# A change to a kernel

A Trainium2 kernel in raw Bass for eight cores. Each change is traced through the code before it is run; then its result is given, and at the end why.

## The inputs

From the reference program:

~~~python
D_MODEL = 1024
BATCH = 16
SEQ = 2048
DEPTH = 2
DEC_BATCH = 128
DEC_SEQ = 8
PAST_LEN = 16384
PAGE_SIZE = 128
N_HEADS = 8
N_KV_HEADS = 2
HEAD_DIM = 64
GQA_GROUP = N_HEADS // N_KV_HEADS
ATTN_WIDTH = N_HEADS * HEAD_DIM
KV_WIDTH = N_KV_HEADS * HEAD_DIM
POOL_WINDOWS = (2, 4, 8, 16)
POOL_WIDTH = D_MODEL - ATTN_WIDTH
POOL_GROUP = POOL_WIDTH // len(POOL_WINDOWS)
POOL_HIST = max(POOL_WINDOWS) - 1
MIX_WIDTH = ATTN_WIDTH + POOL_WIDTH
IN_WIDTH = ATTN_WIDTH + 2 * KV_WIDTH + POOL_WIDTH
WINDOW = 128
BLOCK = WINDOW
ROT_DIM = HEAD_DIM // 4
ROPE_THETA = 500000.0
D_FF = 4 * D_MODEL
N_META = 16
RMS_EPS = 1e-5
kernel_name = "hymba_pool_swa_sink_hybrid_step"
def setup_inputs(seed: int = 0) -> dict:
    key = jax.random.key(seed)
    ks = jax.random.split(key, 17)
    n = lambda k, s, sc=1.0: jax.random.normal(k, s, jnp.float32) * sc
    return {
        "x_prompt": n(ks[0], (BATCH, SEQ, D_MODEL)),
        "x_sample": n(ks[1], (DEC_BATCH, DEC_SEQ, D_MODEL)),
        "cache_k": n(ks[2], (DEPTH, DEC_BATCH, WINDOW, N_KV_HEADS, HEAD_DIM)),
        "cache_v": n(ks[3], (DEPTH, DEC_BATCH, WINDOW, N_KV_HEADS, HEAD_DIM)),
        "state_pool": n(ks[4], (DEPTH, DEC_BATCH, POOL_HIST, POOL_WIDTH)),
        "meta_tokens": n(ks[5], (N_META, D_MODEL)),
        "ln1": 1.0 + n(ks[6], (DEPTH, D_MODEL), 0.02),
        "w_in": n(ks[7], (DEPTH, D_MODEL, IN_WIDTH), D_MODEL ** -0.5),
        "attn_sinks": n(ks[8], (DEPTH, N_HEADS), 0.5),
        "pool_w": n(ks[9], (DEPTH, len(POOL_WINDOWS), POOL_GROUP, POOL_GROUP), POOL_GROUP ** -0.5),
        "pool_scale": 1.0 + n(ks[10], (DEPTH, POOL_WIDTH), 0.1),
        "w_out": n(ks[11], (DEPTH, MIX_WIDTH, D_MODEL), MIX_WIDTH ** -0.5),
        "ln2": 1.0 + n(ks[12], (DEPTH, D_MODEL), 0.02),
        "w_up": n(ks[13], (DEPTH, D_MODEL, D_FF), D_MODEL ** -0.5),
        "w_down": n(ks[14], (DEPTH, D_FF, D_MODEL), D_FF ** -0.5),
        "ln_f": 1.0 + n(ks[15], (D_MODEL,), 0.02),
    }
~~~

## The kernel

This version passes the check below. Parts that the changes do not touch are left out, as marked.

~~~python
import contextlib
import numpy as np
import ml_dtypes
import concourse.bass as bass
import concourse.mybir as mybir
from concourse.bass_utils import run_bass_kernel_spmd
F32 = mybir.dt.float32
BF16 = mybir.dt.bfloat16
AF = mybir.ActivationFunctionType
ALU = mybir.AluOpType
AX = mybir.AxisListType
D = 1024
L = 2
NCORES = 8
SEQ = 2048
PAST = 16384
NEG = -30000.0
SCALE = 0.125
EPS = 1e-5
WINS = (2, 4, 8, 16)
NT = 34
NPIECE = 8
NSLOT = 9
MACROS = [
    [[0, 1], [2, 3, 4, 5], [6, 7, 8, 9], [10, 33, 11, 12]] + [list(range(a, a + 4)) for a in range(13, 33, 4)],
    [[1, 2, 3], [4, 5, 6, 7], [8, 9, 10, 11], [12, 33, 13, 14]] + [list(range(a, a + 4)) for a in range(15, 31, 4)] + [[31, 32]],
]
class Buf:
    def __init__(self, name):
        self.name = name
        self.writers = []
        self.gen_base = []
        self.readers = []
        self.sem = None
        self.cnt = 0
        self.excl = False
class Op:
    __slots__ = ("eng", "fn", "deps", "dma", "ndma", "sembuf", "tok", "epoch", "has_dep", "idx", "cost", "start", "end", "cls")
DEFAULT_COST = {"pe": 0.6, "act": 0.5, "dve": 0.5, "pool": 0.3, "sp": 0.1}
class Sched:
    def __init__(self):
        self.ops = []
        self.epoch = 0
        self.cls = 0
    def op(self, eng, fn, reads=(), writes=(), pwrites=(), dma=0, sembuf=None, cost=None, nbytes=0, after=()):
        o = Op()
        o.eng, o.fn, o.dma, o.ndma, o.sembuf = eng, fn, bool(dma), dma, sembuf
        o.epoch, o.cls = self.epoch, self.cls
        o.has_dep = False
        o.tok = None
        o.idx = len(self.ops)
        o.cost = (cost if cost is not None else DEFAULT_COST[eng], nbytes)
        deps = set(after)
        for b in reads:
# ... lines 55 to 81 left out
def _skip_edge(od, o):
    return od.eng == "pe" and o.eng == "pe" and not od.dma and not o.dma
ENGS = ("pe", "act", "dve", "pool", "sp")
DMA_BW = {"pool": 260e3, "sp": 150e3, "act": 150e3}
DMA_LAT = {"pool": 3.0, "sp": 5.0, "act": 5.0}
HOP_LAT = 0.35
SELF_LAT = 0.06
# ... lines 89 to 138 left out
def lower(nc, sched, stack, final_bufs):
# ... lines 140 to 148 left out
    def newsem(name):
        nsem[0] += 1
        return stack.enter_context(nc.semaphore(name))
    for e in ENGS:
        for idx in order[e]:
# ... lines 154 to 157 left out
                    b.sem = newsem("d_" + b.name)
                b.cnt += 16 * o.ndma
                o.tok = (b.sem, b.cnt)
            elif o.has_dep:
                key = (o.eng, o.epoch)
                if key not in esem:
                    esem[key] = newsem("e_%s_%d" % key)
                    ecnt[key] = 0
                ecnt[key] += 1
                o.tok = (esem[key], ecnt[key])
    finals = [(b.sem, b.cnt) for b in final_bufs if b.sem is not None]
    def emit(engname, eng):
        seen = {}
        for idx in order[engname]:
            o = ops[idx]
            waits = {}
            for d in o.deps:
# ... lines 175 to 178 left out
                k = id(s)
                if k not in waits or waits[k][1] < v:
                    waits[k] = (s, v)
            for k, (s, v) in waits.items():
# ... lines 183 to 187 left out
            if o.dma:
                assert len(r) == o.ndma, (len(r), o.ndma)
                for ins in r:
                    ins.then_inc(o.tok[0], 16)
            elif o.tok is not None:
                r.then_inc(o.tok[0], 1)
        if engname == "sp":
            for s, v in finals:
                eng.wait_ge(s, v)
    with nc.Block() as block:
        block.tensor(lambda e: emit("pe", e))
        block.scalar(lambda e: emit("act", e))
        block.vector(lambda e: emit("dve", e))
        block.gpsimd(lambda e: emit("pool", e))
        block.sync(lambda e: emit("sp", e))
    return nsem[0]
def _bf(a):
    return np.asarray(a, dtype=np.float32).astype(ml_dtypes.bfloat16)
def make_consts():
    c = {}
    c["ident"] = _bf(np.eye(128))
    i = np.arange(128)[:, None]
    j = np.arange(128)[None, :]
    masks = np.full((7, 128, 256), NEG, np.float32)
    prev_ok = j >= i
    own_ok = j <= i
    masks[0, :, :128][prev_ok] = 0
    masks[0, :, 128:][own_ok] = 0
    masks[1, :, :128][prev_ok & (j >= 112)] = 0
    masks[1, :, 128:][own_ok] = 0
    masks[2, :, 128:][own_ok & (j >= 112)] = 0
    r = np.arange(128)
    jj = r // 32
    ii = r % 8
    for T in range(4):
        m = masks[3 + T]
        m[:, :128][np.arange(128)[None, :] >= ii[:, None]] = 0
        ks = np.arange(128) // 8
        ki = np.arange(128) % 8
        ok = (ks[None, :] == (4 * T + jj)[:, None]) & (ki[None, :] <= ii[:, None])
        m[:, 128:][ok] = 0
    c["masks"] = _bf(masks.transpose(1, 0, 2))
    B = np.zeros((28, 128, 128), np.float32)
    tp = np.arange(128)[:, None]
    t = np.arange(128)[None, :]
    for g, w in enumerate(WINS):
        own = ((t - tp >= 0) & (t - tp < w)).astype(np.float32) / w - (tp == t)
        B[0 + g] = own
        prv = ((t + 128 - tp > 0) & (t + 128 - tp < w)).astype(np.float32) / w
# ... lines 237 to 245 left out
        B[16 + g] = so
        for hh in range(2):
            hb = np.zeros((128, 128), np.float32)
            rows = np.arange(120)
            sr, rr = rows // 15, rows % 15
            ok = ((sr[:, None] + 8 * hh) == s_) & (rr[:, None] >= 16 + i_ - w)
            hb[:120] = ok.astype(np.float32) / w
            B[20 + 2 * g + hh] = hb
    c["bmat"] = _bf(B.transpose(1, 0, 2))
    inv = (np.float32(500000.0) ** (-np.arange(0, 16, 2, dtype=np.float32) / np.float32(16))).astype(np.float32)
    rope = np.zeros((128, 18, 32), np.float32)
    for ti in range(18):
        if ti == 0:
# ... lines 259 to 264 left out
        cs_, sn_ = np.cos(ang).astype(np.float32), np.sin(ang).astype(np.float32)
        rope[:, ti, 0:8] = cs_
        rope[:, ti, 8:16] = cs_
        rope[:, ti, 16:24] = -sn_
        rope[:, ti, 24:32] = sn_
    c["rope"] = rope
    return c
class Banks:
    def __init__(self, free):
        self.free = list(free)
    def take(self, n):
        if len(self.free) < n:
            return None
        got, self.free = self.free[:n], self.free[n:]
        return got
    def take_adjacent(self):
        for a in self.free:
            for b in self.free:
                if b == a + 1:
                    self.free.remove(a)
                    self.free.remove(b)
                    return [a, b]
        return None
    def give(self, *banks):
        self.free.extend(banks)
def build_program():
    nc = bass.Bass("TRN2", target_bir_lowering=False)
    dt_in = lambda n, s, d=F32: nc.dram_tensor(n, list(s), d, kind="ExternalInput").ap()
    dt_out = lambda n, s: nc.dram_tensor(n, list(s), F32, kind="ExternalOutput").ap()
    dt_tmp = lambda n, s, d: nc.dram_tensor(n, list(s), d, kind="Internal").ap()
    x_p = dt_in("x_p", [2, SEQ, D])
    x_s = dt_in("x_s", [128, D])
    meta = dt_in("meta", [16, D])
# ... lines 298 to 327 left out
    S = Sched()
    stack = contextlib.ExitStack()
    allbufs = []
    def sb(name, shape, dt=F32):
        t = stack.enter_context(nc.sbuf_tensor("s_" + name, list(shape), dt))
        b = Buf(name)
        allbufs.append(b)
        return t, b
    def sbn(name, n, shape, dt=F32):
        ts, bs = [], []
        for i in range(n):
            t, b = sb("%s%d" % (name, i), shape, dt)
            ts.append(t)
            bs.append(b)
        return ts, bs
    h_t, h_b = sbn("h", NSLOT, [128, D])
    xn2T_t, _ = sbn("xn2T", 2, [128, 8, 512], BF16)
    xn2T_b = [[Buf("xn2T_%d_%d" % (q, j)) for j in range(4)] for q in range(2)]
    wup_t, wup_b = sbn("wup", 2, [128, 8, 512], BF16)
    wdn_t, wdn_b = sbn("wdn", 2, [128, 4, D], BF16)
    aT_t, aT_b = sbn("aT", 2, [128, 4, 512], BF16)
    r_t, r_b = sbn("relu", 1, [128, 512])
    win_t, _ = sb("win", [128, 8, 1280], BF16)
    win_b = [Buf("winA"), Buf("winB")]
    allbufs.extend(win_b)
    wout_t, wout_b = sb("wout", [128, 8, D], BF16)
    fold_b = [Buf("fold%d" % g) for g in range(4)]
    pw_t, pw_b = sb("pw", [128, 4, 128], BF16)
    ident_t, ident_b = sb("ident", [128, 128], BF16)
    masks_t, masks_b = sb("masks", [128, 7, 256], BF16)
    bmat_t, bmat_b = sb("bmat", [128, 20, 128], BF16)
    smasks_b, sbmat_b = Buf("smasks"), Buf("sbmat")
    allbufs.extend([smasks_b, sbmat_b])
    rope_t, rope_b = sb("rope", [128, 18, 32])
    lnf_t, lnf_b = sb("lnf", [128, D])
    g_t, g_b = sbn("gbc", 2, [128, D])
    pscale_t, pscale_b = sb("pscale", [128, L * 4])
    sinkb_t, sinkb_b = sb("sinkb", [128, L * 8])
    sinkc_t, sinkc_b = sb("sinkc", [128, L * 2])
    eps_t, eps_b = sb("eps", [128, 1])
    xhat_t, xhat_b = sbn("xhat", 2, [128, D], BF16)
    xnT_t, xnT_b = sbn("xnT", 2, [128, 8, 128], BF16)
    qk_t, qk_b = sbn("qk", 2, [128, 640], BF16)
    rt_t, rt_b = sbn("ropet", 2, [128, 10, 16])
    vu_t, vu_b = sbn("vu", 6, [128, 640], BF16)
    kT_t, kT_b = sbn("kT", 5, [128, 2, 128], BF16)
    kTs_t, kTs_b = sb("kTs", [64, 2, 128], BF16)
    qT_t, qT_b = sbn("qT", 2, [128, 4, 128], BF16)
    qTs_t, qTs_b = sb("qTs", [64, 8, 128], BF16)
    P_t, _ = sbn("P", 2, [128, 8, 256], BF16)
    PT_t, _ = sbn("PT", 2, [128, 8, 2, 128], BF16)
    a_t, _ = sb("a", [128, 512], BF16)
    mix_t, mix_b = sbn("mixT", 2, [128, 8, 128], BF16)
    kvf_t, kvf_b = sb("kvf", [128, 256])
    st_t, _ = sbn("stat", 2, [128, 64])
    st_g = [[[Buf("statg%d_%d_%d" % (i, g, k)) for k in range(3)] for g in range(2)] for i in range(2)]
    stn_t, stn_b = sbn("statn", 8, [128, 4])
    sts_t, _ = sbn("stats", 4, [128, 8])
    sts_b = [[Buf("stats%d_%d" % (i, k)) for k in range(3)] for i in range(4)]
    P_bg = [[Buf("Pg%d_%d" % (i, g)) for g in range(2)] for i in range(2)]
    PT_bg = [[Buf("PTg%d_%d" % (i, g)) for g in range(2)] for i in range(2)]
    a_bg = [Buf("ag%d" % g) for g in range(2)]
    kc_b = [Buf("kc%d" % i) for i in range(2)]
    vc_b = [Buf("vc%d" % i) for i in range(2)]
    allbufs.extend(kc_b + vc_b)
    uf_t, uf_b = sb("uf", [128, 512])
    ps_all = stack.enter_context(nc.psum_tensor("ps_all", [128, 8, 512], F32))
    ps_t = [ps_all[:, i, :] for i in range(8)]
    ps_b = [Buf("ps%d" % i) for i in range(8)]
    for b in ps_b:
        b.excl = True
    UPB, DNB = (0, 1), (2, 3)
    banks = Banks((4, 5, 6, 7))
    up_db = [[Buf("upd%d_%d" % (l, p)) for p in range(NPIECE)] for l in range(L)]
    dn_db = [[Buf("dnd%d_%d" % (l, p)) for p in range(NPIECE)] for l in range(L)]
    hs_db = [Buf("hsd%d" % t) for t in range(NT)]
    out_b = Buf("dram_out")
    cvt_b = [Buf("cvt%d" % i) for i in range(2)]
    win_db, wout_db = Buf("wind"), Buf("woutd")
    wst_b = [[Buf("wst%d_%d" % (k, i)) for i in range(2)] for k in range(2)]
    allbufs.extend([out_b] + wst_b[0] + wst_b[1])
    def _nbytes(ap):
        n = 1
        for x in ap.shape:
            n *= x
        return n * (2 if ap.dtype == BF16 else 4)
    def dmas(eng, pairs, reads=(), writes=(), sembuf=None, after=()):
        def fn(e):
            return [e.dma_start(out=o, in_=i) for (o, i) in pairs]
        return S.op(eng, fn, reads=reads, writes=writes, dma=len(pairs), sembuf=sembuf, after=after,
                    cost=(0.1 if eng == "sp" else 1.0) * len(pairs), nbytes=sum(max(_nbytes(o), _nbytes(i)) for (o, i) in pairs))
    def dma(eng, out, in_, reads=(), writes=(), sembuf=None, after=()):
        return dmas(eng, [(out, in_)], reads=reads, writes=writes, sembuf=sembuf, after=after)
    def act(fn, reads, writes, pw=(), cost=None):
        return S.op("act", fn, reads=reads, writes=writes, pwrites=pw, cost=cost)
    def dve(fn, reads, writes, pw=(), cost=None):
        return S.op("dve", fn, reads=reads, writes=writes, pwrites=pw, cost=cost)
    def pe(fn, reads, writes, pw=(), cost=None):
        return S.op("pe", fn, reads=reads, writes=writes, pwrites=pw, cost=cost)
    def bcast_mid(ap2d, n):
        p, x = ap2d.shape
        return ap2d.unsqueeze(1).to_broadcast([p, n, x])
    def bcast_last(ap2d, n):
        p, x = ap2d.shape
        return ap2d.unsqueeze(2).to_broadcast([p, x, n])
    first_pe = []
    preloaded = set()
    def load_x(l, ti, hs):
        early = [first_pe[-2]] if l == 0 and 2 <= len(first_pe) < 8 else []
        if l == 1:
            dma("sp", h_t[hs][:], hs_d[ti], reads=[hs_db[ti]], writes=[h_b[hs]], sembuf=h_b[hs])
        elif ti == 0:
            dve(lambda e: e.memset(h_t[hs][:], 0.0), [], [h_b[hs]])
            dma("sp", h_t[hs][112:128, :], meta, writes=[h_b[hs]], sembuf=h_b[hs])
        elif ti == 33:
            dma("sp", h_t[hs][:], x_s, writes=[h_b[hs]], sembuf=h_b[hs])
        else:
            seq, r = divmod(ti - 1, 16)
            dma("sp", h_t[hs][:], x_p[seq, r * 128:(r + 1) * 128, :], writes=[h_b[hs]], sembuf=h_b[hs], after=early)
# ... lines 447 to 460 left out
    def up_src(l, p):
        return w_up[l][:, p * 512:(p + 1) * 512].rearrange("(k p) n -> p k n", p=128)
    def dn_src(l, p):
        return w_dn[l][p * 512:(p + 1) * 512, :].rearrange("(c p) n -> p c n", p=128)
# ... lines 465 to 470 left out
    def convert_next():
        i = n_cvt[0]
        if i >= len(converts):
            return
        n_cvt[0] += 1
        last = len(S.ops) - 1
        while S.ops[last].eng != "pe":
            last -= 1
        out, in_, db = converts[i]
        dma("pool", out, in_, writes=[db, cvt_b[i % 2]], sembuf=cvt_b[i % 2], after=[last])
    SEQ_M = [(l, m) for l in range(L) for m in range(len(MACROS[l]))]
    def cast_piece(l, m, p):
        return l == 0 and m < 2 + p % 2
# ... lines 484 to 493 left out
                dma("sp", up_d[l, p], flat, reads=[wup_b[s]], writes=[up_db[l][p]], sembuf=wst_b[0][s])
        else:
            dma("pool", flat, up_d[l, p], reads=[up_db[l][p]], writes=[wup_b[s]], sembuf=wup_b[s])
    def load_dn(gp):
        q, p = divmod(gp, NPIECE)
        if q >= len(SEQ_M):
            return
        l, m = SEQ_M[q]
        s = gp % 2
        flat = wdn_t[s][:].rearrange("p k n -> p (k n)")
        if cast_piece(l, m, p):
            dma("pool", wdn_t[s][:], dn_src(l, p), writes=[wdn_b[s]], sembuf=wdn_b[s])
            if m == 1 + p % 2:
                dma("sp", dn_d[l, p], flat, reads=[wdn_b[s]], writes=[dn_db[l][p]], sembuf=wst_b[1][s])
        else:
            dma("pool", flat, dn_d[l, p], reads=[dn_db[l][p]], writes=[wdn_b[s]], sembuf=wdn_b[s])
    def tile_info(ti):
        if ti == 0:
            return dict(kind="meta", rope=0, mask=2)
        if ti == 33:
            return dict(kind="sample", rope=17)
        seq, r = divmod(ti - 1, 16)
        return dict(kind="prompt", seq=seq, r=r, rope=1 + r, mask=(1 if r == 0 else 0))
    def ring_slot(ti):
        if ti == 0:
            return 4
        return ti % 4
    def prev_slot(ti):
        info = tile_info(ti)
        if info["kind"] == "prompt":
            return 4 if info["r"] == 0 else ring_slot(ti - 1)
        return None
    n_norm = [0]
    def norm_stat():
        n_norm[0] += 1
        return stn_t[n_norm[0] % 8], stn_b[n_norm[0] % 8]
    def norm_T(hs, gi, dstT, dstT_b, par, bank):
        sT, sB = norm_stat()
        xh, xhb = xhat_t[par], xhat_b[par]
        act(lambda e: e.activation(out=xh[:], in_=h_t[hs][:], func=AF.Square, accum_out=sT[:, 0:1]),
            [h_b[hs]], [xhb, sB], cost=1.25)
        act(lambda e: e.activation(out=sT[:, 1:2], in_=sT[:, 0:1], func=AF.Ln, bias=eps_t[:, 0:1], scale=1.0 / D),
            [sB, eps_b], [sB], cost=0.3)
        act(lambda e: e.activation(out=sT[:, 2:3], in_=sT[:, 1:2], func=AF.Exp, scale=-0.5), [sB], [sB], cost=0.21)
        dve(lambda e: e.scalar_tensor_tensor(out=xh[:], in0=h_t[hs][:], scalar=sT[:, 2:3], in1=g_t[gi][:], op0=ALU.mult, op1=ALU.mult),
            [h_b[hs], sB, g_b[gi]], [xhb], cost=1.29)
        trps = ps_t[bank].bitcast(BF16)
        def tr(e):
            r = None
            for k in range(8):
                r = e.transpose(out=trps[:, k * 128:(k + 1) * 128], in_=xh[:, k * 128:(k + 1) * 128], identity=ident_t[:])
            return r
        t_op = pe(tr, [xhb, ident_b], [ps_b[bank]], cost=0.45)
        if gi == 0:
            first_pe.append(t_op)
        act(lambda e: e.activation(out=dstT[:, 0:4, :], in_=trps[:, 0:512].rearrange("p (k t) -> p k t", k=4), func=AF.Copy),
            [ps_b[bank]], [], pw=[dstT_b], cost=0.6)
        dve(lambda e: e.tensor_copy(out=dstT[:, 4:8, :], in_=trps[:, 512:1024].rearrange("p (k t) -> p k t", k=4)),
            [ps_b[bank]], [], pw=[dstT_b], cost=0.43)
    def lend(parent, child):
        child.writers = sorted(set(parent.writers + parent.readers + parent.gen_base))
        child.gen_base = list(child.writers)
        child.readers = []
    def give_back(parent, children):
        for c in children:
            parent.readers.extend(c.writers + c.readers + c.gen_base)
    def sample_attention(l, par, qT, qTb, kT_own, kT_own_b, vu_own, vu_own_b, kcT_t, kcT_b, mix, mixb):
        P, PT, asb = P_t[par], PT_t[par], a_t
        chains = [[None] * 2 for _ in range(4)]
        own = []
        for T in range(2):
            for g in range(2):
                i = 2 * T + g
                c = dict(P=Buf("sP%d%d" % (T, g)), PT=Buf("sPT%d%d" % (T, g)), a=Buf("sa%d%d" % (T, g)),
                         st=sts_b[i][0], st2=sts_b[i][1], st3=sts_b[i][2], i=i)
                lend(P_bg[par][0], c["P"])
# ... lines 570 to 573 left out
        def step(T, bk, vc, vcb):
            G = range(2)
# ... lines 576 to 586 left out
                def sscores(e, g=g, T=T, bank=bk[g]):
                    r = None
                    for j_ in range(4):
                        s_ = 4 * T + j_
                        lt = qT[:].rearrange("p h t -> p (h t)")[:, (g * 16 + s_) * 32:(g * 16 + s_ + 1) * 32]
                        e.matmul(ps_t[bank][32 * j_:32 * j_ + 32, 0:128], lhsT=lt, rhs=kcT_t[:, j_, g, :], start=True, stop=True,
                                 tile_position=(0, 32 * j_))
                        r = e.matmul(ps_t[bank][32 * j_:32 * j_ + 32, 128:256], lhsT=lt, rhs=kT_own[:, g, :], start=True, stop=True,
                                     tile_position=(0, 32 * j_))
                    return r
# ... lines 597 to 613 left out
                def sptr(e, g=g):
                    e.transpose(out=ptps[g][:, 0:128], in_=P[:, slot[g], 0:128], identity=ident_t[:])
                    return e.transpose(out=ptps[g][:, 128:256], in_=P[:, slot[g], 128:256], identity=ident_t[:])
# ... lines 617 to 620 left out
                def spv(e, g=g, vc=vc, bank=bk[g]):
                    r = None
                    for j_ in range(4):
                        dst = ps_t[bank][32 * j_:32 * j_ + 32, 256:320]
                        e.matmul(dst, lhsT=PT[:, slot[g], 0, 32 * j_:32 * j_ + 32], rhs=vc[:, j_, g * 64:(g + 1) * 64], start=True, stop=False,
                                 tile_position=(0, 32 * j_))
                        r = e.matmul(dst, lhsT=PT[:, slot[g], 1, 32 * j_:32 * j_ + 32], rhs=vu_own[:, g * 64:(g + 1) * 64], start=False, stop=True,
                                     tile_position=(0, 32 * j_))
                    return r
# ... lines 630 to 634 left out
                def satr(e, g=g):
                    return e.transpose(out=aTs[g][g * 64:g * 64 + 64, 0:128], in_=asb[:, acol[g]:acol[g] + 64], identity=ident_t[:],
                                       tile_position=(0, 64 * g))
# ... lines 638 to 662 left out
            def kctr(e, kcTps=kcTps, kc=kc):
                r = None
                for j_ in range(4):
                    for kv in range(2):
                        c = (j_ * 2 + kv) * 128
                        r = e.transpose(out=kcTps[0:64, c:c + 128], in_=kc[:, j_, kv * 64:(kv + 1) * 64], identity=ident_t[:])
                return r
# ... lines 670 to 694 left out
            def mm(e, g=g, bk=bk):
                r = None
                for hf in range(2):
                    r = e.matmul(ps_t[bk[hf]][:], lhsT=pw_t[:, g, :], rhs=wout_t[:, 4 + g, hf * 512:(hf + 1) * 512], start=True, stop=True)
                return r
# ... lines 700 to 706 left out
    def load_rest():
        dma("sp", masks_t[:, 0:3, :], masks_d[:, 0:3, :], writes=[masks_b], after=[first_pe[0]], sembuf=masks_b)
        dma("sp", bmat_t[:, 0:16, :], bmat_d[:, 0:16, :], writes=[bmat_b], after=[first_pe[0]], sembuf=bmat_b)
        dma("sp", g_t[1][:], gbc[0, 1], writes=[g_b[1]], after=[first_pe[0]], sembuf=g_b[1])
    def load_sample_consts():
        dma("sp", masks_t[:, 3:7, :], masks_d[:, 3:7, :], writes=[smasks_b], after=[first_pe[-1]], sembuf=smasks_b)
        dma("sp", bmat_t[:, 8:20, :], bmat_d[:, 16:28, :], writes=[sbmat_b], after=[first_pe[-1]], sembuf=sbmat_b)
        dma("sp", sinkc_t[:], sinkc, writes=[sinkc_b], after=[first_pe[-1]], sembuf=sinkc_b)
    def att_tile(l, ti, hs, par, q, j, me, older):
        info = tile_info(ti)
        kind = info["kind"]
        kv_only = kind == "meta" and l == L - 1
        rs_ = ring_slot(ti) if kind != "sample" else 5
        vu_own, vu_own_b = vu_t[rs_], vu_b[rs_]
        kT_own, kT_own_b = (kT_t[rs_], kT_b[rs_]) if kind != "sample" else (kTs_t, kTs_b)
# ... lines 722 to 747 left out
        v0 = 0 if wide else 128
        def inproj(bank, c0, c1, wb, o=0):
            def fn(e):
                r = None
                for k in range(8):
                    r = e.matmul(ps_t[bank][:, o:o + c1 - c0], lhsT=xnT[:, k, :], rhs=win_t[:, k, c0:c1],
                                 start=(k == 0), stop=(k == 7))
                return r
            pe(fn, [xnTb] + [win_b[i] for i in wb], [ps_b[bank]], cost=8 * (c1 - c0) / 2370.0)
# ... lines 757 to 763 left out
        qk, qkb = qk_t[par], qk_b[par]
# ... lines 765 to 813 left out
        def qktr(e):
            r = None
            if sample:
                for hh in range(8):
                    r = e.transpose(out=qTps[0:64, hh * 128:(hh + 1) * 128], in_=qk[:, hh * 64:(hh + 1) * 64], identity=ident_t[:])
                for kv in range(2):
                    r = e.transpose(out=kTps[0:64, kv * 128:(kv + 1) * 128], in_=qk[:, 512 + kv * 64:512 + (kv + 1) * 64], identity=ident_t[:])
                return r
            if not kv_only:
                for c in range(4):
                    r = e.transpose(out=qTps[:, c * 128:(c + 1) * 128], in_=qk[:, c * 128:(c + 1) * 128], identity=ident_t[:])
            return e.transpose(out=kTps[:, 0:128], in_=qk[:, 512:640], identity=ident_t[:])
# ... lines 826 to 851 left out
        kcT_t, kcT_b = PT_t[par][0:64, 4:8, :, :].rearrange("p h f t -> p (h f t)").rearrange("p (j k t) -> p j k t", j=4, k=2), PT_bg[par][1]
        if kind == "sample":
            dmas("pool", [(hist_t[0:120, hh, :], stp[l, 8 * hh:8 * hh + 8].rearrange("s r f -> (s r) f")) for hh in range(2)],
                 writes=[hist_b], sembuf=hist_b)
        while True:
            bk = banks.take(1)
            if bk:
                break
            yield False
        bdT, = bk
        def poolB(e):
            r = None
            for g in range(4):
                uo = vu_own[:, 128 + g * 128:128 + (g + 1) * 128]
                dst = ps_t[bdT][:, g * 128:(g + 1) * 128]
                if kind == "meta":
                    e.matmul(dst, lhsT=uo, rhs=bmat_t[:, 8 + g, :], start=True, stop=False)
                    r = e.matmul(dst, lhsT=uo, rhs=bmat_t[:, 12 + g, :], start=False, stop=True)
                elif kind == "prompt":
                    up = vu_t[prev_slot(ti)][:, 128 + g * 128:128 + (g + 1) * 128]
                    e.matmul(dst, lhsT=up, rhs=bmat_t[:, 4 + g, :], start=True, stop=False)
                    r = e.matmul(dst, lhsT=uo, rhs=bmat_t[:, 0 + g, :], start=False, stop=True)
                else:
                    for hh in range(2):
                        e.matmul(dst, lhsT=hist_t[0:120, hh, g * 128:(g + 1) * 128], rhs=bmat_t[0:120, 12 + 2 * g + hh, :],
                                 start=(hh == 0), stop=False)
                    r = e.matmul(dst, lhsT=uo, rhs=bmat_t[:, 8 + g, :], start=False, stop=True)
            return r
        rd = [vu_own_b, sbmat_b if kind == "sample" else bmat_b]
        if kind == "meta":
            rd.append(sbmat_b)
        if kind == "prompt":
            rd.append(vu_b[prev_slot(ti)])
        if kind == "sample":
            rd.append(hist_b)
        pe(poolB, rd, [ps_b[bdT]], cost=0.5)
        act(lambda e: e.activation(out=mix[:, 4:8, :], in_=ps_t[bdT][:].rearrange("p (g t) -> p g t", g=4), func=AF.Copy),
            [ps_b[bdT]], [], pw=[mixb], cost=0.6)
        banks.give(bdT)
        yield True
        if kind != "sample":
            ps_slot = prev_slot(ti)
            if ps_slot is None:
                kT_prev, kT_prev_b, vu_prev, vu_prev_b = kT_own, kT_own_b, vu_own, vu_own_b
            else:
                kT_prev, kT_prev_b = kT_t[ps_slot], kT_b[ps_slot]
                vu_prev, vu_prev_b = vu_t[ps_slot], vu_b[ps_slot]
            P, PT = P_t[par], PT_t[par]
            Pg, PTg = P_bg[par], PT_bg[par]
            sT, sG = st_t[par], st_g[par]
            mask3d = masks_t[:, info["mask"], :].rearrange("p (s k) -> p s k", s=2)
            mask4d = mask3d.unsqueeze(2).to_broadcast([128, 2, 2, 128])
            def st_scores(g, ba, bb_):
                Ba = sG[g][0]
                def scores(e):
                    r = None
                    for pr, bk in ((0, ba), (1, bb_)):
                        lhs = qT[:, g * 2 + pr, :]
                        e.matmul(ps_t[bk][:, 0:256], lhsT=lhs, rhs=kT_prev[:].rearrange("p h k -> p (h k)"), start=True, stop=True)
                        r = e.matmul(ps_t[bk][:, 256:512], lhsT=lhs, rhs=kT_own[:].rearrange("p h k -> p (h k)"), start=True, stop=True)
                    return r
                pe(scores, [qTb, kT_prev_b, kT_own_b], [ps_b[ba], ps_b[bb_]], cost=0.45)
                for hf, bk in ((0, ba), (1, bb_)):
                    v4 = ps_t[bk][:].rearrange("p (s h k) -> p h s k", s=2, h=2)
                    cc0 = g * 4 + hf * 2
                    m4 = ps_t[bk][:].rearrange("p (s h k) -> p s h k", s=2, h=2)
                    dve(lambda e, m4=m4: e.tensor_tensor(out=m4, in0=m4, in1=mask4d, op=ALU.add), [ps_b[bk], masks_b], [ps_b[bk]], cost=0.69)
                    dve(lambda e, v4=v4, cc0=cc0: e.tensor_reduce(out=sT[:, cc0:cc0 + 2], in_=v4, axis=AX.XY, op=ALU.max),
                        [ps_b[bk]], [], pw=[Ba], cost=0.69)
                c0, c1 = g * 4, g * 4 + 4
                dve(lambda e: e.scalar_tensor_tensor(out=sT[:, 8 + c0:8 + c1], in0=sT[:, c0:c1], scalar=SCALE, in1=sinkb_t[:, l * 8 + c0:l * 8 + c1],
                                                     op0=ALU.mult, op1=ALU.max),
                    [Ba, sinkb_b], [Ba], cost=0.17)
                dve(lambda e: e.tensor_scalar(out=sT[:, 16 + c0:16 + c1], in0=sT[:, 8 + c0:8 + c1], scalar1=-1.0, scalar2=None, op0=ALU.mult),
                    [Ba], [Ba], cost=0.17)
            def st_exp(g, ba, bb_):
                Ba, Bb, Bc = sG[g]
                c0, c1 = g * 4, g * 4 + 4
                for h4 in range(4):
                    bk = ba if h4 < 2 else bb_
                    hh = g * 4 + h4
                    v3 = ps_t[bk][:].rearrange("p (s h k) -> p h s k", s=2, h=2)[:, h4 % 2]
                    act(lambda e, v3=v3, hh=hh: e.activation(out=P[:, hh, :].rearrange("p (s k) -> p s k", s=2), in_=v3, func=AF.Exp,
                                                                   bias=sT[:, 16 + hh:17 + hh], scale=SCALE,
                                                                   accum_out=sT[:, 24 + hh:25 + hh]),
                        [ps_b[bk], Ba], [], pw=[Pg[g], Bb], cost=0.62)
                dve(lambda e: e.tensor_tensor(out=sT[:, 32 + c0:32 + c1], in0=sinkb_t[:, l * 8 + c0:l * 8 + c1], in1=sT[:, 16 + c0:16 + c1], op=ALU.add),
                    [Ba, sinkb_b], [Bc], cost=0.17)
                act(lambda e: e.activation(out=sT[:, 40 + c0:40 + c1], in_=sT[:, 32 + c0:32 + c1], func=AF.Exp), [Bc], [Bc], cost=0.23)
                dve(lambda e: e.tensor_tensor(out=sT[:, 48 + c0:48 + c1], in0=sT[:, 40 + c0:40 + c1], in1=sT[:, 24 + c0:24 + c1], op=ALU.add), [Bc, Bb], [Bc], cost=0.17)
                dve(lambda e: e.reciprocal(out=sT[:, 56 + c0:56 + c1], in_=sT[:, 48 + c0:48 + c1]), [Bc], [Bc], cost=0.18)
                def normalise(e):
                    r = None
                    for hh in range(c0, c1):
                        r = e.tensor_scalar(out=P[:, hh, :], in0=P[:, hh, :], scalar1=sT[:, 56 + hh:57 + hh], scalar2=None, op0=ALU.mult)
                    return r
                dve(normalise, [Bc, Pg[g]], [Pg[g]], cost=0.6)
            def st_pt(g, bpt):
                ptps = ps_t[bpt].bitcast(BF16)
                def ptr(e):
                    r = None
                    for h4 in range(4):
                        for hf in range(2):
                            c = (h4 * 2 + hf) * 128
                            r = e.transpose(out=ptps[:, c:c + 128], in_=P[:, g * 4 + h4, hf * 128:(hf + 1) * 128], identity=ident_t[:])
                    return r
                pe(ptr, [Pg[g], ident_b], [ps_b[bpt]], cost=0.45)
                dst = PT[:, g * 4:(g + 1) * 4, :, :].rearrange("p h f t -> p (h f t)")
                if g == 0:
                    act(lambda e: e.activation(out=dst, in_=ptps[:, :], func=AF.Copy), [ps_b[bpt]], [PTg[g]], cost=1.05)
                else:
                    dve(lambda e: e.tensor_copy(out=dst, in_=ptps[:, :]), [ps_b[bpt]], [PTg[g]], cost=0.69)
            def st_pv(bpv):
                def pv(e):
                    r = None
                    for hf, v in ((0, vu_prev), (1, vu_own)):
                        for kv in range(2):
                            r = e.matmul(ps_t[bpv][kv * 64:(kv + 1) * 64, :].rearrange("p (c t) -> p c t", c=4), lhsT=v[:, kv * 64:(kv + 1) * 64],
                                         rhs=PT[:].rearrange("p (c k) f t -> p k f c t", k=2)[:, kv, hf], start=(hf == 0), stop=(hf == 1),
                                         tile_position=(0, kv * 64))
                    return r
                pe(pv, [PTg[0], PTg[1], vu_prev_b, vu_own_b], [ps_b[bpv]], cost=0.6)
                act(lambda e: e.activation(out=mix[:, 0:4, :].rearrange("p c t -> p (c t)"), in_=ps_t[bpv][:], func=AF.Copy),
                    [ps_b[bpv]], [], pw=[mixb], cost=0.6)
            while score_lock[0] is not None:
                yield False
            score_lock[0] = ti
            def grab(n):
                while True:
                    got = banks.take(n)
                    if got:
                        return got
                    yield False
            s0 = yield from grab(2)
            st_scores(0, *s0)
            yield True
            s1 = yield from grab(2)
            st_scores(1, *s1)
            st_exp(0, *s0)
            banks.give(*s0)
            yield True
            b, = yield from grab(1)
            st_pt(0, b)
            banks.give(b)
            st_exp(1, *s1)
            banks.give(*s1)
            score_lock[0] = None
            me.add("scored")
            yield True
            b, = yield from grab(1)
            st_pt(1, b)
            banks.give(b)
            yield True
            b, = yield from grab(1)
            st_pv(b)
            banks.give(b)
            yield True
        else:
            yield from sample_attention(l, par, qT, qTb, kT_own, kT_own_b, vu_own, vu_own_b, kcT_t, kcT_b, mix, mixb)
        if l and l not in folded:
            folded.add(l)
            fold_pool(l)
        while True:
            bk = banks.take(2)
            if bk:
                break
            yield False
        for hf, bo in enumerate(bk):
            def oproj(e, hf=hf, bo=bo):
                r = None
                for c in range(8):
                    r = e.matmul(ps_t[bo][:], lhsT=mix[:, c, :], rhs=wout_t[:, c, hf * 512:(hf + 1) * 512], start=(c == 0), stop=(c == 7))
                return r
            pe(oproj, [mixb, wout_b] + fold_b, [ps_b[bo]], cost=1.73)
            dve(lambda e, hf=hf, bo=bo: e.tensor_tensor(out=h_t[hs][:, hf * 512:(hf + 1) * 512], in0=h_t[hs][:, hf * 512:(hf + 1) * 512],
                                                        in1=ps_t[bo][:], op=ALU.add), [h_b[hs], ps_b[bo]], [h_b[hs]], cost=0.69)
        banks.give(*bk)
        yield True
        while True:
            bk = banks.take(1)
            if bk:
                break
            yield False
        norm_T(hs, 1, xn2T_t[q % 2][:, :, j * 128:(j + 1) * 128], xn2T_b[q % 2][j], par, bk[0])
        banks.give(*bk)
        yield True
    DEPTH, LAG = 3, 2
# ... lines 1039 to 1041 left out
    def att_phase(q):
        l, m = SEQ_M[q]
        tiles = [(ti, j) for j, ti in enumerate(MACROS[l][m])]
        if m == 0 and 0 not in MACROS[l][m]:
            tiles = [(0, None)] + tiles
        inflight, nxt = [], 0
        lag = LAG if q else 1
        while nxt < len(tiles) or inflight:
            if nxt < len(tiles) and len(inflight) < DEPTH and (not inflight or inflight[-1][1] >= lag):
                ti, j = tiles[nxt]
                nxt += 1
# ... lines 1053 to 1065 left out
    def mlp_phase(q):
# ... lines 1067 to 1076 left out
            def mm(e):
                r = None
                for k in range(8):
                    r = e.matmul(ps_t[bk][:, 0:n], lhsT=wup_t[s][:, k, fc * 128:(fc + 1) * 128],
                                 rhs=x2[:, k, 0:n], start=(k == 0), stop=(k == 7))
                return r
# ... lines 1083 to 1085 left out
        def dn(p, j):
# ... lines 1087 to 1090 left out
            for hf in range(2):
                db = DNB[hf]
                def mm(e, hf=hf, db=db):
                    r = None
                    for fc in range(4):
                        r = e.matmul(ps_t[db][:], lhsT=aT[:, fc, j * 128:(j + 1) * 128],
                                     rhs=wdn_t[s][:, fc, hf * 512:(hf + 1) * 512], start=(fc == 0), stop=(fc == 3))
                    return r
# ... lines 1099 to 1122 left out
        info = tile_info(ti)
        par = ti % 2
        sT, sB = norm_stat()
# ... lines 1126 to 1154 left out
    banks.free = [b for b in banks.free if b not in UPB]
# ... lines 1156 to 1183 left out
_CACHE = {}
def kernel(x_prompt, x_sample, cache_k, cache_v, state_pool, meta_tokens, ln1, w_in, attn_sinks,
# ... lines 1186 to 1203 left out
    h4 = (rows // 8) % 4
# ... lines 1205 to 1221 left out
    R = res.results
# ... lines 1223 to 1232 left out
~~~

## The check

Each version is built for the chip and then run in the instruction-level simulator with its race detector on. The run must end, and the outputs must be finite and agree with the reference within bounds. A version can fail by a data race, a semaphore race, a deadlock, NaN or inf, wrong values, a read of memory that it has not written, or a refusal by the build. The simulator fills memory that was never written with NaN and refuses most reads of bytes that still belong to an earlier tile. The race detector takes semaphore waits and drains, with what follows from them, as order. Queue order serves between TensorE's matmuls and transposes, except in the row-tile case below; on another engine it does not order a compute instruction's write after an earlier compute instruction's read, whatever the distance. It also counts as data races, when nothing orders them, two engines on one PSUM bank and 32-partition quadrant, reads included; two matmuls from different row tiles of one tiling mode into one bank and quadrant; and two Pool instructions in which different Q7 cores both read or both write the same 16 partitions, the cores being counted from each operand's start partition. A wait on an engine's compute instruction covers its earlier compute instructions. Most reads of SBUF or PSUM bytes last written under another tensor's name are refused, padding included.

## Change 1, to the kernel above

~~~diff
--- before.py
+++ after.py
@@ -6,6 +6,7 @@
 from concourse.bass_utils import run_bass_kernel_spmd
 F32 = mybir.dt.float32
 BF16 = mybir.dt.bfloat16
+U16 = mybir.dt.uint16
 AF = mybir.ActivationFunctionType
 ALU = mybir.AluOpType
 AX = mybir.AxisListType
@@ -209,13 +210,12 @@
     i = np.arange(128)[:, None]
     j = np.arange(128)[None, :]
     masks = np.full((7, 128, 256), NEG, np.float32)
-    prev_ok = j >= i
-    own_ok = j <= i
-    masks[0, :, :128][prev_ok] = 0
-    masks[0, :, 128:][own_ok] = 0
-    masks[1, :, :128][prev_ok & (j >= 112)] = 0
-    masks[1, :, 128:][own_ok] = 0
-    masks[2, :, 128:][own_ok & (j >= 112)] = 0
+    masks[0:3] = 0
+    masks[0, :, :128][j >= i] = 1
+    masks[0, :, 128:][(j >= i) & (j < 112)] = NEG
+    masks[1, :, :128][(j >= i) | (j < 112)] = NEG
+    masks[1, :, 128:][j > i] = 1
+    masks[2, :, :128][j <= i] = 1
     r = np.arange(128)
     jj = r // 32
     ii = r % 8
@@ -379,8 +379,10 @@
     a_t, _ = sb("a", [128, 512], BF16)
     mix_t, mix_b = sbn("mixT", 2, [128, 8, 128], BF16)
     kvf_t, kvf_b = sb("kvf", [128, 256])
-    st_t, _ = sbn("stat", 2, [128, 64])
-    st_g = [[[Buf("statg%d_%d_%d" % (i, g, k)) for k in range(3)] for g in range(2)] for i in range(2)]
+    st_t, _ = sbn("stat", 2, [128, 96])
+    st_g = [[Buf("statg%d_%d" % (i, k)) for k in range(4)] for i in range(2)]
+    dtmp_t, dtmp_b = sb("dtmp", [128, 512])
+    ad_t, ad_b = sb("adiag", [128, 512], BF16)
     stn_t, stn_b = sbn("statn", 8, [128, 4])
     sts_t, _ = sbn("stats", 4, [128, 8])
     sts_b = [[Buf("stats%d_%d" % (i, k)) for k in range(3)] for i in range(4)]
@@ -509,11 +511,11 @@
             dma("pool", flat, dn_d[l, p], reads=[dn_db[l][p]], writes=[wdn_b[s]], sembuf=wdn_b[s])
     def tile_info(ti):
         if ti == 0:
-            return dict(kind="meta", rope=0, mask=2)
+            return dict(kind="meta", rope=0, mask=(1, 0))
         if ti == 33:
             return dict(kind="sample", rope=17)
         seq, r = divmod(ti - 1, 16)
-        return dict(kind="prompt", seq=seq, r=r, rope=1 + r, mask=(1 if r == 0 else 0))
+        return dict(kind="prompt", seq=seq, r=r, rope=1 + r, mask=((0, 128) if r == 0 else None))
     def ring_slot(ti):
         if ti == 0:
             return 4
@@ -899,78 +901,87 @@
             P, PT = P_t[par], PT_t[par]
             Pg, PTg = P_bg[par], PT_bg[par]
             sT, sG = st_t[par], st_g[par]
-            mask3d = masks_t[:, info["mask"], :].rearrange("p (s k) -> p s k", s=2)
-            mask4d = mask3d.unsqueeze(2).to_broadcast([128, 2, 2, 128])
-            def st_scores(g, ba, bb_):
-                Ba = sG[g][0]
+            sel = masks_t[:, 0, 0:128].bitcast(U16).unsqueeze(1).to_broadcast([128, 4, 128])
+            m_own = masks_t[:, 1, 128:256].unsqueeze(1).to_broadcast([128, 8, 128])
+            m_prev = masks_t[:, 2, 0:128].unsqueeze(1).to_broadcast([128, 8, 128])
+            Pv = P[:, 0:4, :].rearrange("p h s -> p (h s)").rearrange("p (h k) -> p h k", h=8)
+            PTf = P[:, 4:8, :].rearrange("p h s -> p (h s)").rearrange("p (h k) -> p h k", h=8)
+            Ba, Bb, Bc, Bd = sG
+            def st_diag():
+                q4 = qk[:, 0:512].rearrange("p (c f) -> p c f", c=4)
+                k4 = qk[:, 512:640].unsqueeze(1).to_broadcast([128, 4, 128])
+                dve(lambda e: e.tensor_tensor(out=dtmp_t[:].rearrange("p (c f) -> p c f", c=4), in0=q4, in1=k4, op=ALU.mult), [qkb], [dtmp_b], cost=0.7)
+                dve(lambda e: e.tensor_reduce(out=sT[:, 64:72], in_=dtmp_t[:].rearrange("p (h d) -> p h d", h=8), axis=AX.X, op=ALU.add),
+                    [dtmp_b], [Bd], cost=0.6)
+            def st_scores(g, bo, bp):
                 def scores(e):
                     r = None
-                    for pr, bk in ((0, ba), (1, bb_)):
+                    for pr in range(2):
                         lhs = qT[:, g * 2 + pr, :]
-                        e.matmul(ps_t[bk][:, 0:256], lhsT=lhs, rhs=kT_prev[:].rearrange("p h k -> p (h k)"), start=True, stop=True)
-                        r = e.matmul(ps_t[bk][:, 256:512], lhsT=lhs, rhs=kT_own[:].rearrange("p h k -> p (h k)"), start=True, stop=True)
+                        e.matmul(ps_t[bo][:, pr * 256:(pr + 1) * 256], lhsT=lhs, rhs=kT_own[:].rearrange("p h k -> p (h k)"), start=True, stop=True)
+                        r = e.matmul(ps_t[bp][:, pr * 256:(pr + 1) * 256], lhsT=lhs, rhs=kT_prev[:].rearrange("p h k -> p (h k)"), start=True, stop=True)
                     return r
-                pe(scores, [qTb, kT_prev_b, kT_own_b], [ps_b[ba], ps_b[bb_]], cost=0.45)
-                for hf, bk in ((0, ba), (1, bb_)):
-                    v4 = ps_t[bk][:].rearrange("p (s h k) -> p h s k", s=2, h=2)
-                    cc0 = g * 4 + hf * 2
-                    m4 = ps_t[bk][:].rearrange("p (s h k) -> p s h k", s=2, h=2)
-                    dve(lambda e, m4=m4: e.tensor_tensor(out=m4, in0=m4, in1=mask4d, op=ALU.add), [ps_b[bk], masks_b], [ps_b[bk]], cost=0.69)
-                    dve(lambda e, v4=v4, cc0=cc0: e.tensor_reduce(out=sT[:, cc0:cc0 + 2], in_=v4, axis=AX.XY, op=ALU.max),
-                        [ps_b[bk]], [], pw=[Ba], cost=0.69)
-                c0, c1 = g * 4, g * 4 + 4
-                dve(lambda e: e.scalar_tensor_tensor(out=sT[:, 8 + c0:8 + c1], in0=sT[:, c0:c1], scalar=SCALE, in1=sinkb_t[:, l * 8 + c0:l * 8 + c1],
-                                                     op0=ALU.mult, op1=ALU.max),
+                pe(scores, [qTb, kT_prev_b, kT_own_b], [ps_b[bo], ps_b[bp]], cost=0.45)
+                s3 = ps_t[bo].rearrange("p (h k) -> p h k", h=4)
+                p3 = ps_t[bp].rearrange("p (h k) -> p h k", h=4)
+                dve(lambda e: e.copy_predicated(out=s3, mask=sel, data=p3), [ps_b[bp], masks_b], [ps_b[bo]], cost=0.69)
+                if info["mask"] is not None:
+                    a_, o_ = info["mask"]
+                    madd = masks_t[:, a_, o_:o_ + 128].unsqueeze(1).to_broadcast([128, 4, 128])
+                    dve(lambda e: e.tensor_tensor(out=s3, in0=s3, in1=madd, op=ALU.add), [ps_b[bo], masks_b], [ps_b[bo]], cost=0.69)
+                dve(lambda e: e.tensor_reduce(out=sT[:, g * 4:g * 4 + 4], in_=s3, axis=AX.X, op=ALU.max), [ps_b[bo]], [], pw=[Ba], cost=0.69)
+            def st_exp(b0, b1):
+                dve(lambda e: e.scalar_tensor_tensor(out=sT[:, 8:16], in0=sT[:, 0:8], scalar=SCALE, in1=sinkb_t[:, l * 8:l * 8 + 8], op0=ALU.mult, op1=ALU.max),
                     [Ba, sinkb_b], [Ba], cost=0.17)
-                dve(lambda e: e.tensor_scalar(out=sT[:, 16 + c0:16 + c1], in0=sT[:, 8 + c0:8 + c1], scalar1=-1.0, scalar2=None, op0=ALU.mult),
-                    [Ba], [Ba], cost=0.17)
-            def st_exp(g, ba, bb_):
-                Ba, Bb, Bc = sG[g]
-                c0, c1 = g * 4, g * 4 + 4
-                for h4 in range(4):
-                    bk = ba if h4 < 2 else bb_
-                    hh = g * 4 + h4
-                    v3 = ps_t[bk][:].rearrange("p (s h k) -> p h s k", s=2, h=2)[:, h4 % 2]
-                    act(lambda e, v3=v3, hh=hh: e.activation(out=P[:, hh, :].rearrange("p (s k) -> p s k", s=2), in_=v3, func=AF.Exp,
-                                                                   bias=sT[:, 16 + hh:17 + hh], scale=SCALE,
-                                                                   accum_out=sT[:, 24 + hh:25 + hh]),
-                        [ps_b[bk], Ba], [], pw=[Pg[g], Bb], cost=0.62)
-                dve(lambda e: e.tensor_tensor(out=sT[:, 32 + c0:32 + c1], in0=sinkb_t[:, l * 8 + c0:l * 8 + c1], in1=sT[:, 16 + c0:16 + c1], op=ALU.add),
-                    [Ba, sinkb_b], [Bc], cost=0.17)
-                act(lambda e: e.activation(out=sT[:, 40 + c0:40 + c1], in_=sT[:, 32 + c0:32 + c1], func=AF.Exp), [Bc], [Bc], cost=0.23)
-                dve(lambda e: e.tensor_tensor(out=sT[:, 48 + c0:48 + c1], in0=sT[:, 40 + c0:40 + c1], in1=sT[:, 24 + c0:24 + c1], op=ALU.add), [Bc, Bb], [Bc], cost=0.17)
-                dve(lambda e: e.reciprocal(out=sT[:, 56 + c0:56 + c1], in_=sT[:, 48 + c0:48 + c1]), [Bc], [Bc], cost=0.18)
+                dve(lambda e: e.scalar_tensor_tensor(out=sT[:, 8:16], in0=sT[:, 64:72], scalar=SCALE, in1=sT[:, 8:16], op0=ALU.mult, op1=ALU.max),
+                    [Ba, Bd], [Ba], cost=0.17)
+                dve(lambda e: e.tensor_scalar(out=sT[:, 16:24], in0=sT[:, 8:16], scalar1=-1.0, scalar2=None, op0=ALU.mult), [Ba], [Ba], cost=0.17)
+                for hh in range(8):
+                    bk = b0 if hh < 4 else b1
+                    act(lambda e, hh=hh, bk=bk: e.activation(out=Pv[:, hh, :], in_=ps_t[bk][:, (hh % 4) * 128:(hh % 4 + 1) * 128], func=AF.Exp,
+                                                             bias=sT[:, 16 + hh:17 + hh], scale=SCALE, accum_out=sT[:, 24 + hh:25 + hh]),
+                        [ps_b[bk], Ba], [], pw=[Pg[0], Bb], cost=0.52)
+                dve(lambda e: e.tensor_tensor(out=sT[:, 32:40], in0=sinkb_t[:, l * 8:l * 8 + 8], in1=sT[:, 16:24], op=ALU.add), [Ba, sinkb_b], [Bc], cost=0.17)
+                dve(lambda e: e.scalar_tensor_tensor(out=sT[:, 40:48], in0=sT[:, 64:72], scalar=SCALE, in1=sT[:, 16:24], op0=ALU.mult, op1=ALU.add),
+                    [Ba, Bd], [Bc], cost=0.17)
+                act(lambda e: e.activation(out=sT[:, 48:64], in_=sT[:, 32:48], func=AF.Exp), [Bc], [Bc], cost=0.23)
+                dve(lambda e: e.tensor_tensor(out=sT[:, 88:96], in0=sT[:, 48:56], in1=sT[:, 56:64], op=ALU.add), [Bc], [Bc], cost=0.17)
+                dve(lambda e: e.tensor_tensor(out=sT[:, 88:96], in0=sT[:, 88:96], in1=sT[:, 24:32], op=ALU.add), [Bc, Bb], [Bc], cost=0.17)
+                dve(lambda e: e.reciprocal(out=sT[:, 72:80], in_=sT[:, 88:96]), [Bc], [Bc], cost=0.18)
                 def normalise(e):
                     r = None
-                    for hh in range(c0, c1):
-                        r = e.tensor_scalar(out=P[:, hh, :], in0=P[:, hh, :], scalar1=sT[:, 56 + hh:57 + hh], scalar2=None, op0=ALU.mult)
+                    for hh in range(8):
+                        r = e.tensor_scalar(out=Pv[:, hh, :], in0=Pv[:, hh, :], scalar1=sT[:, 72 + hh:73 + hh], scalar2=None, op0=ALU.mult)
                     return r
-                dve(normalise, [Bc, Pg[g]], [Pg[g]], cost=0.6)
-            def st_pt(g, bpt):
+                dve(normalise, [Bc, Pg[0]], [Pg[0]], cost=1.6)
+                dve(lambda e: e.tensor_tensor(out=sT[:, 80:88], in0=sT[:, 56:64], in1=sT[:, 72:80], op=ALU.mult), [Bc], [Bd], cost=0.17)
+                v4 = vu_own[:, 0:128].unsqueeze(1).to_broadcast([128, 4, 128]).rearrange("p c (k d) -> p c k d", k=2)
+                p4 = sT[:, 80:88].rearrange("p (c k) -> p c k", c=4).unsqueeze(3).to_broadcast([128, 4, 2, 64])
+                dve(lambda e: e.tensor_tensor(out=ad_t[:].rearrange("p (c k d) -> p c k d", c=4, k=2), in0=v4, in1=p4, op=ALU.mult),
+                    [Bd, vu_own_b], [ad_b], cost=0.7)
+            def st_pt(bpt):
                 ptps = ps_t[bpt].bitcast(BF16)
                 def ptr(e):
                     r = None
-                    for h4 in range(4):
-                        for hf in range(2):
-                            c = (h4 * 2 + hf) * 128
-                            r = e.transpose(out=ptps[:, c:c + 128], in_=P[:, g * 4 + h4, hf * 128:(hf + 1) * 128], identity=ident_t[:])
+                    for hh in range(8):
+                        r = e.transpose(out=ptps[:, hh * 128:(hh + 1) * 128], in_=Pv[:, hh, :], identity=ident_t[:])
                     return r
-                pe(ptr, [Pg[g], ident_b], [ps_b[bpt]], cost=0.45)
-                dst = PT[:, g * 4:(g + 1) * 4, :, :].rearrange("p h f t -> p (h f t)")
-                if g == 0:
-                    act(lambda e: e.activation(out=dst, in_=ptps[:, :], func=AF.Copy), [ps_b[bpt]], [PTg[g]], cost=1.05)
-                else:
-                    dve(lambda e: e.tensor_copy(out=dst, in_=ptps[:, :]), [ps_b[bpt]], [PTg[g]], cost=0.69)
+                pe(ptr, [Pg[0], ident_b], [ps_b[bpt]], cost=0.45)
+                act(lambda e: e.activation(out=PTf.rearrange("p h t -> p (h t)"), in_=ptps[:, :], func=AF.Copy), [ps_b[bpt]], [Pg[1]], cost=1.05)
+                dve(lambda e: e.tensor_tensor(out=PT[:, :, 0, :], in0=PTf, in1=m_prev, op=ALU.mult), [Pg[1], masks_b], [PTg[0]], cost=0.75)
+                dve(lambda e: e.tensor_tensor(out=PT[:, :, 1, :], in0=PTf, in1=m_own, op=ALU.mult), [Pg[1], masks_b], [PTg[1]], cost=0.75)
             def st_pv(bpv):
                 def pv(e):
                     r = None
                     for hf, v in ((0, vu_prev), (1, vu_own)):
                         for kv in range(2):
-                            r = e.matmul(ps_t[bpv][kv * 64:(kv + 1) * 64, :].rearrange("p (c t) -> p c t", c=4), lhsT=v[:, kv * 64:(kv + 1) * 64],
-                                         rhs=PT[:].rearrange("p (c k) f t -> p k f c t", k=2)[:, kv, hf], start=(hf == 0), stop=(hf == 1),
-                                         tile_position=(0, kv * 64))
+                            e.matmul(ps_t[bpv][kv * 64:(kv + 1) * 64, :].rearrange("p (c t) -> p c t", c=4), lhsT=v[:, kv * 64:(kv + 1) * 64],
+                                     rhs=PT[:].rearrange("p (c k) f t -> p k f c t", k=2)[:, kv, hf], start=(hf == 0), stop=False,
+                                     tile_position=(0, kv * 64))
+                    for c in range(4):
+                        r = e.matmul(ps_t[bpv][:, c * 128:(c + 1) * 128], lhsT=ad_t[:, c * 128:(c + 1) * 128], rhs=ident_t[:], start=False, stop=True)
                     return r
-                pe(pv, [PTg[0], PTg[1], vu_prev_b, vu_own_b], [ps_b[bpv]], cost=0.6)
+                pe(pv, [PTg[0], PTg[1], vu_prev_b, vu_own_b, ad_b, ident_b], [ps_b[bpv]], cost=0.85)
                 act(lambda e: e.activation(out=mix[:, 0:4, :].rearrange("p c t -> p (c t)"), in_=ps_t[bpv][:], func=AF.Copy),
                     [ps_b[bpv]], [], pw=[mixb], cost=0.6)
             while score_lock[0] is not None:
@@ -982,24 +993,21 @@
                     if got:
                         return got
                     yield False
+            st_diag()
             s0 = yield from grab(2)
             st_scores(0, *s0)
+            banks.give(s0[1])
             yield True
             s1 = yield from grab(2)
             st_scores(1, *s1)
-            st_exp(0, *s0)
-            banks.give(*s0)
-            yield True
-            b, = yield from grab(1)
-            st_pt(0, b)
-            banks.give(b)
-            st_exp(1, *s1)
-            banks.give(*s1)
+            banks.give(s1[1])
+            st_exp(s0[0], s1[0])
+            banks.give(s0[0], s1[0])
             score_lock[0] = None
             me.add("scored")
             yield True
             b, = yield from grab(1)
-            st_pt(1, b)
+            st_pt(b)
             banks.give(b)
             yield True
             b, = yield from grab(1)
~~~

### Trace

1. Hunks in order.
   - `U16` is a new dtype name.
   - `make_consts`: `masks[0:3]` become a selector, two additive masks and two 0/1 multipliers.
   - `st_t` grows from 64 to 96 columns, with four Bufs per parity.
   - `dtmp_t` [128, 512] F32 and `ad_t` [128, 512] BF16 are new, one copy each.
   - `tile_info` carries a mask pair or None.
   - `st_diag` is new and reads `qk`.
   - `st_scores` writes own scores to bank `bo` and previous scores to `bp`, then merges them with `copy_predicated`.
   - `st_exp` covers eight heads in `P[:, 0:4]`.
   - `st_pt` transposes once into `P[:, 4:8]` and multiplies into both halves of `PT`.
   - `st_pv` adds four `ad_t` matmuls.
   - The driver gives `bp` back early.

2. Do the masks keep the window? The old allowed set was previous j >= i and own j <= i. The selector is 1 at j >= i, so the merged score is previous there and own for j < i. Own j = i comes from `st_diag`. After the transpose the partition is the key and the free index is the query. `masks[1, :, 128:][j > i] = 1` keeps own key < query, and `masks[2, :, :128][j <= i] = 1` keeps previous key >= query. These agree.

3. First prompt tile: `(0, 128)` adds NEG at j >= i, j < 112, which leaves previous 112..127. Meta tile: `(1, 0)` adds NEG at j >= i or j < 112, which leaves own 112 <= j < i. Meta padding rows 0..111 now receive a diagonal term. Their `h` is memset to 0.0, so q, k and v are 0, the score is 0 and the added product is 0. No NaN arises.

4. Head order: `lhs = qT[:, g * 2 + pr, :]` against `kT[:]` gives columns pr*256 + kv*128 + k, hence slot g*4 + 2*pr + kv. `st_diag` multiplies chunk c of q by the 128 k columns and reduces 64 at a time, giving slot 2c + kv. The slots match. The maximum includes sink and diagonal, so every exponent is at most 0.

5. Is `copy_predicated` legal on its operands? Its inputs are `sel` (SBUF) and `p3` (PSUM); its output is fp32 PSUM. The Trainium skill's PSUM page allows VectorE one PSUM tensor input, and there is only one here. Element 1.0 in bf16 is 0x3F80, nonzero as U16. The mask bytes come from the `masks_t[:, 0:3, :]` load, under the same tensor name. The op lists `ps_b[bp]` as read and `ps_b[bo]` as written, so it follows the scores. The early `banks.give(s0[1])` happens after the reader is recorded.

6. PV accumulation: hf = 0 starts rows 0-63 and 64-127, which are separate quadrants. hf = 1 accumulates. The four added matmuls use `start=False`, and `ad_t` against identity yields features on rows and tokens on columns. `ad_t` columns are (c, k, d), matching row kv*64 + d and column c*128 + t. Bits are already set on all 512 columns in all four quadrants.

7. Statistics columns: 0:8 max, 8:16, 16:24, 24:32 sums, 32:48 exponents in, 48:64 out, 64:72 diagonal, 72:80 reciprocal, 80:88 diagonal weight, 88:96 total. None exceeds 96, and the Buf lists name each producer: Ba for 0:24, Bb for 24:32, Bc for 32:64 and 72:80 and 88:96, Bd for 64:72 and 80:88.

8. Does the single `ad_t` survive until its reader? It is written in `st_exp` under `score_lock`; the lock is released, and `st_pv` is recorded two yields later. For q = 0, `lag = LAG if q else 1` puts the next tile one step behind. If both tiles have equal step counts and are advanced oldest first, tile 0 releases the lock and tile 1 records its first scores in that round. In the next round tile 0 records `st_pt` while tile 1 records `st_exp`, overwriting `ad_t`. Then tile 0's `st_pv` takes tile 1's diagonal product. Buf tracking would order this without a race, leaving wrong values. The deciding part of `att_phase` is left out, so this stays possible. The new `qk` read has a similar question against the tile two later, with its gate also left out.

9. Is there room in SBUF? The tensors are large enough to need adding, per partition in bytes after the change:
   - h 36864, xn2T 16384, wup 16384, wdn 16384: 86016.
   - aT 8192, relu 2048, win 20480, wout 16384: 133120.
   - pw 1024, ident 256, masks 3584, bmat 5120, rope 2304: 145408.
   - lnf 4096, g 8192, pscale 32, sinkb 64, sinkc 16, eps 4: 157812.
   - xhat 4096, xnT 4096, qk 2560, ropet 1280: 169844.
   - vu 7680, kT 2560, kTs 512, qT 2048, qTs 2048: 184692.
   - P 8192, PT 8192, a 1024, mixT 4096, kvf 1024: 207220.
   - stat 768, statn 128, stats 128, uf 2048: 210292.
   - dtmp 2048, adiag 1024: 213364.

10. The Trainium skill's SBUF page gives 224 KiB active less 16 KiB descriptor scratch, about 208 KiB, which is 212992 bytes. The old total is 213364 - 2048 - 1024 - 256 = 210036, which fits with 2956 to spare. The growth is 3328, so the new total exceeds the limit by 372 bytes. Alignment padding or any unprinted allocation could only raise it. Every one of these is entered on the same `stack` and is never released before lowering, so no reuse offsets it. The page's "about" leaves a small doubt.

11. Ranking: the allocation overflow is met first, while `build_program` enters the tensors, and it does not depend on a schedule. The `ad_t` overwrite could matter only if the kernel were built. The mask and head-order checks close. The forecast is that the build refuses the kernel for lack of SBUF space.

Verdict before the run: the build refuses it (chance of passing: 7 in 100).

### Result

The version was refused by the build.

~~~text
AssertionError: ran out of SBUF while allocating tensor s_uf (dt.float32[128, 512]); need 2048B, have 1344B (base=228000, top=229344)
  line 1200, in kernel: _CACHE["nc"] = build_program()[0]
  line 395, in build_program: uf_t, uf_b = sb("uf", [128, 512])
  line 332, in sb: t = stack.enter_context(nc.sbuf_tensor("s_" + name, list(shape), dt))
~~~

## Why change 1 failed

Another version passed the same check. Against the failing version:

~~~diff
--- before.py
+++ after.py
@@ -382,7 +382,6 @@
     st_t, _ = sbn("stat", 2, [128, 96])
     st_g = [[Buf("statg%d_%d" % (i, k)) for k in range(4)] for i in range(2)]
     dtmp_t, dtmp_b = sb("dtmp", [128, 512])
-    ad_t, ad_b = sb("adiag", [128, 512], BF16)
     stn_t, stn_b = sbn("statn", 8, [128, 4])
     sts_t, _ = sbn("stats", 4, [128, 8])
     sts_b = [[Buf("stats%d_%d" % (i, k)) for k in range(3)] for i in range(4)]
@@ -906,6 +905,7 @@
             m_prev = masks_t[:, 2, 0:128].unsqueeze(1).to_broadcast([128, 8, 128])
             Pv = P[:, 0:4, :].rearrange("p h s -> p (h s)").rearrange("p (h k) -> p h k", h=8)
             PTf = P[:, 4:8, :].rearrange("p h s -> p (h s)").rearrange("p (h k) -> p h k", h=8)
+            adv = P[:, 0:2, :].rearrange("p h s -> p (h s)")
             Ba, Bb, Bc, Bd = sG
             def st_diag():
                 q4 = qk[:, 0:512].rearrange("p (c f) -> p c f", c=4)
@@ -955,10 +955,6 @@
                     return r
                 dve(normalise, [Bc, Pg[0]], [Pg[0]], cost=1.6)
                 dve(lambda e: e.tensor_tensor(out=sT[:, 80:88], in0=sT[:, 56:64], in1=sT[:, 72:80], op=ALU.mult), [Bc], [Bd], cost=0.17)
-                v4 = vu_own[:, 0:128].unsqueeze(1).to_broadcast([128, 4, 128]).rearrange("p c (k d) -> p c k d", k=2)
-                p4 = sT[:, 80:88].rearrange("p (c k) -> p c k", c=4).unsqueeze(3).to_broadcast([128, 4, 2, 64])
-                dve(lambda e: e.tensor_tensor(out=ad_t[:].rearrange("p (c k d) -> p c k d", c=4, k=2), in0=v4, in1=p4, op=ALU.mult),
-                    [Bd, vu_own_b], [ad_b], cost=0.7)
             def st_pt(bpt):
                 ptps = ps_t[bpt].bitcast(BF16)
                 def ptr(e):
@@ -967,6 +963,10 @@
                         r = e.transpose(out=ptps[:, hh * 128:(hh + 1) * 128], in_=Pv[:, hh, :], identity=ident_t[:])
                     return r
                 pe(ptr, [Pg[0], ident_b], [ps_b[bpt]], cost=0.45)
+                v4 = vu_own[:, 0:128].unsqueeze(1).to_broadcast([128, 4, 128]).rearrange("p c (k d) -> p c k d", k=2)
+                p4 = sT[:, 80:88].rearrange("p (c k) -> p c k", c=4).unsqueeze(3).to_broadcast([128, 4, 2, 64])
+                dve(lambda e: e.tensor_tensor(out=adv.rearrange("p (c k d) -> p c k d", c=4, k=2), in0=v4, in1=p4, op=ALU.mult),
+                    [Bd, vu_own_b], [Pg[0]], cost=0.7)
                 act(lambda e: e.activation(out=PTf.rearrange("p h t -> p (h t)"), in_=ptps[:, :], func=AF.Copy), [ps_b[bpt]], [Pg[1]], cost=1.05)
                 dve(lambda e: e.tensor_tensor(out=PT[:, :, 0, :], in0=PTf, in1=m_prev, op=ALU.mult), [Pg[1], masks_b], [PTg[0]], cost=0.75)
                 dve(lambda e: e.tensor_tensor(out=PT[:, :, 1, :], in0=PTf, in1=m_own, op=ALU.mult), [Pg[1], masks_b], [PTg[1]], cost=0.75)
@@ -979,9 +979,11 @@
                                      rhs=PT[:].rearrange("p (c k) f t -> p k f c t", k=2)[:, kv, hf], start=(hf == 0), stop=False,
                                      tile_position=(0, kv * 64))
                     for c in range(4):
-                        r = e.matmul(ps_t[bpv][:, c * 128:(c + 1) * 128], lhsT=ad_t[:, c * 128:(c + 1) * 128], rhs=ident_t[:], start=False, stop=True)
+                        for kv in range(2):
+                            r = e.matmul(ps_t[bpv][kv * 64:(kv + 1) * 64, c * 128:(c + 1) * 128], lhsT=adv[:, c * 128 + kv * 64:c * 128 + kv * 64 + 64],
+                                         rhs=ident_t[:], start=False, stop=(c == 3), tile_position=(0, kv * 64))
                     return r
-                pe(pv, [PTg[0], PTg[1], vu_prev_b, vu_own_b, ad_b, ident_b], [ps_b[bpv]], cost=0.85)
+                pe(pv, [PTg[0], PTg[1], vu_prev_b, vu_own_b, ident_b, Pg[0]], [ps_b[bpv]], cost=0.85)
                 act(lambda e: e.activation(out=mix[:, 0:4, :].rearrange("p c t -> p (c t)"), in_=ps_t[bpv][:], func=AF.Copy),
                     [ps_b[bpv]], [], pw=[mixb], cost=0.6)
             while score_lock[0] is not None:
~~~

The rule comes from the message: `s_uf` must fit between the allocator's `base` and `top`, and `need 2048B, have 1344B` says it does not. 229344 - 228000 = 1344, so it is 704 bytes short. The bytes come from the code. Relative to the version before change 1, three additions sit below `uf`:
- `dtmp` [128, 512] F32 adds 2048.
- `adiag` [128, 512] BF16 adds 1024.
- The two `stat` tensors grow from 64 to 96 columns, 2 x 32 x 4 = 256.

Together that is 3328. Without them the base would be 224672, leaving 4672 free before `uf` and 2624 after it. The message names `uf` only because it is entered after them.

The repair deletes `ad_t, ad_b = sb("adiag", [128, 512], BF16)`. The base becomes 226976, 2368 bytes are free, and 320 remain after `uf`. `dtmp` and the wider `stat` stay.

The diagonal product moves to `adv`, the first 512 columns of `P`. It is written after `ptr` has read `Pv`: both ops name `Pg[0]`, and `pv` now lists `Pg[0]` as a read. This is a real saving of space, not a silenced check.

On a chip. The build refuses this version, so no program exists and nothing reaches a chip.

The trace in hindsight. Steps 9 and 10 decided it. The itemised sum recounts to 213364, and growth to 3328.

Step 10 is false in "exceeds the limit by 372 bytes": the shortfall is 704. Its list without `uf` gives 211316 against a base of 228000, a gap of 16684, likely 16384 of scratch plus 300 of padding or unprinted tensors. Its "2956 to spare" is 2624. The result settles its "small doubt".

Step 10's "never released before lowering" rests on left-out lines. Step 8 rests on the left-out part of `att_phase`; its overwrite is not run. The passing version does not have that single shared buffer: `adv` lies in `P_t[par]`, under `Pg[0]`. The passing version keeps the same read of `qk` in `st_diag` and passed the check, so that read was not a fault there.

To carry over. When a change adds SBUF tensors to a nearly full kernel, add every allocation per partition, include scratch and the padding of small tensors, and test the total at the last allocation.
